# A change to a kernel

A Trainium2 kernel in raw Bass. Each change is traced through the code before it is run; then its result is given, and at the end why.

## The inputs

From the reference program:

~~~python
D_MODEL = 1024
BATCH = 1
SEQ = 512
DEPTH = 2
GRID_W = 64
CTX_LEN = 256
N_EVEN = (DEPTH + 1) // 2
N_ODD = DEPTH // 2
EPS = 1e-6
ROPE_BASE = 10000.0
RET_HEADS = 4
RET_DK = 128
RET_DV = 128
RET_CHUNK = 128
RET_QK = RET_HEADS * RET_DK
RET_VW = RET_HEADS * RET_DV
LRU_WIDTH = 512
LRU_BLOCKS = 8
LRU_BLOCK = LRU_WIDTH // LRU_BLOCKS
LRU_CONV = 4
LRU_C = 8.0
AB_SPLITS = (RET_QK, 2 * RET_QK, 2 * RET_QK + RET_VW, 2 * RET_QK + 2 * RET_VW,
             2 * RET_QK + 2 * RET_VW + LRU_WIDTH)
AB_IN = 2 * RET_QK + 2 * RET_VW + 2 * LRU_WIDTH
AB_MIX = RET_VW + LRU_WIDTH
MLA_HEADS = 16
MLA_NOPE = 64
MLA_ROPE = 32
MLA_V = 64
MLA_Q_RANK = 384
MLA_KV_RANK = 256
MLA_IN = MLA_Q_RANK + MLA_KV_RANK + MLA_ROPE
MLA_Q_BLOCK = 128
MLA_SCALE = (MLA_NOPE + MLA_ROPE) ** -0.5
MOE_GROUPS = 4
MOE_PER_GROUP = 8
MOE_EXPERTS = MOE_GROUPS * MOE_PER_GROUP
MOE_TOPK = 2
MOE_HIDDEN = 512
MOE_BLOCK = 128
kernel_name = 'hybrid_retention_rglru_mla_hmoe_dit'
~~~

The reference program's inputs, by name, type and shape:

~~~text
x: float32 [1, 512, 1024]
c: float32 [1, 1024]
ctx: float32 [1, 256, 1024]
c_ctx: float32 [1024]
ada_w: float32 [2, 1024, 6144]
ada_b: float32 [2, 6144]
norm_g: float32 [2, 2, 1024]
ab_w_in: float32 [1, 1024, 3072]
ab_w_out: float32 [1, 1024, 1024]
ret_decay_logit: float32 [1, 2, 4]
lru_conv_w: float32 [1, 4, 512]
lru_conv_b: float32 [1, 512]
lru_gate_w: float32 [1, 2, 2, 8, 64, 64]
lru_gate_b: float32 [1, 2, 2, 512]
lru_lambda: float32 [1, 2, 512]
mla_w_in: float32 [1, 1024, 672]
mla_q_norm_g: float32 [1, 384]
mla_kv_norm_g: float32 [1, 256]
mla_w_uq: float32 [1, 384, 1536]
mla_w_ukv: float32 [1, 256, 2048]
mla_w_out: float32 [1, 1024, 1024]
moe_group_w: float32 [2, 1024, 4]
moe_group_b: float32 [2, 4]
moe_expert_w: float32 [2, 1024, 32]
moe_expert_b: float32 [2, 32]
moe_w_gate: float32 [2, 32, 1024, 512]
moe_w_up: float32 [2, 32, 1024, 512]
moe_w_down: float32 [2, 32, 512, 1024]
final_norm_g: float32 [1024]
~~~

## The kernel

This version passes the check below. Parts that the changes do not touch are left out, as marked.

~~~python
import math
from contextlib import ExitStack
import numpy as np
import concourse.bass as bass
from concourse import mybir
F32 = mybir.dt.float32
I32 = mybir.dt.int32
ALU = mybir.AluOpType
ACT = mybir.ActivationFunctionType
AX = mybir.AxisListType.X
P = 128
DM = 1024
SEQ = 512
CTX = 256
TOK = CTX + SEQ
DEPTH = 2
KD = DM // P
CT = CTX // P
NT = TOK // P
# ... lines 20 to 22 left out
RH, RD = 4, 128
LW = 512
LT = LW // P
# ... lines 26 to 32 left out
G, EPG = 4, 8
E = G * EPG
HID = 512
HT_N = HID // P
CAP = P
ROUTES = G + E
BLOCKS = E + 2 * NT - 1
NONE = 4096
class Chain:
    def __init__(self, eng, sem, base=0):
        self.eng, self.sem, self.n = eng, sem, base
# ... lines 44 to 47 left out
class Scope:
    def __init__(self, nc, tag):
        self.nc, self.tag, self.stack, self.sems = nc, tag, ExitStack(), []
# ... lines 51 to 58 left out
    def sb(self, name, shape, dt=F32, side=None):
        return self.stack.enter_context(self.nc.sbuf_tensor(f"{self.tag}_{name}", shape, dt, side=side))
    def ps(self, name, shape, dt=F32):
        return self.stack.enter_context(self.nc.psum_tensor(f"{self.tag}_{name}", shape, dt))
    def sem(self, name):
        self.sems.append(self.nc.alloc_semaphore(f"{self.tag}_{name}"))
        return self.sems[-1]
# ... lines 66 to 68 left out
    V = nc.vector
# ... lines 70 to 75 left out
def constants(nc, c):
    with Scope(nc, "const") as s:
# ... lines 78 to 80 left out
        def _(pool):
            nc.gpsimd.memset(c.ident[:], 0.0).then_inc(zeroed, 1)
# ... lines 83 to 89 left out
def carve(space):
    used = [0]
    def piece(_name, shape):
        size = math.prod(shape[1:])
        part = space[:, used[0]:used[0] + size]
        used[0] += size
        if len(shape) == 3:
            return part.rearrange("p (a b) -> p a b", a=shape[1])
        if len(shape) == 4:
            return part.rearrange("p (a b c) -> p a b c", a=shape[1], b=shape[2])
        return part
    return piece
class RowNorm:
    def __init__(self, nc, c, a, s, t0, x_ready, sb):
        self.nc, self.c, self.a, self.t0, self.x_ready, self.T = nc, c, a, t0, x_ready, NT - t0
        T = self.T
        self.g = sb("ng", [P, DM])
        self.junk = sb("njunk", [P, DM])
        self.ms, self.root, self.rstd, self.tmp = (s.sb(n, [P, T]) for n in ("nms", "nroot", "nrstd", "ntmp"))
        self.eps = s.sb("neps", [P, 1])
        self.g_ready, self.eps_set, self.sq_done, self.root_done = (
            s.sem(n) for n in ("norm_g_ready", "norm_eps_set", "norm_sq_done", "norm_root_done"))
    def square(self, act, t):
        nc, col = self.nc, slice(t, t + 1)
        if t == 0:
            act.wait_ge(self.eps_set, 1)
        self.x_ready(act, t)
        nc.scalar.activation(self.junk[:], self.c.X[:, self.t0 + t, :], ACT.Square,
                             accum_out=self.ms[:, col]).then_inc(self.sq_done, 1)
        act.wait_ge(self.sq_done, t + 1)
        nc.scalar.activation(self.root[:, col], self.ms[:, col], ACT.Sqrt, scale=1.0 / DM,
                             bias=self.eps[:]).then_inc(self.root_done, 1)
    def inverse(self, dve, link, t):
        col = slice(t, t + 1)
# ... lines 124 to 188 stand in the diff
            V.memset(self.eps[:], EPS).then_inc(self.eps_set, 1)
        dve.wait_ge(self.g_ready, 16)
        dve.wait_ge(self.m_ready, 16 * len(self.streams))
        for st in self.streams:
# ... lines 193 to 235 stand in the diff
    link(V.tensor_tensor(tmp, rstd, rstd, ALU.mult))
    link(V.tensor_tensor(tmp, tmp, ms, ALU.mult))
    link(V.tensor_scalar(tmp, tmp, -0.5, 1.5, ALU.mult, ALU.add))
    link(V.tensor_tensor(rstd, rstd, tmp, ALU.mult))
# ... lines 240 to 243 left out
def load_rows(eng, c, a, ready):
    for t in range(NT):
        rows = a["ctx"][0, t * P:(t + 1) * P, :] if t < CT else a["x"][0, (t - CT) * P:(t - CT + 1) * P, :]
        eng.dma_start(c.X[:, t, :], rows).then_inc(ready[t], 16)
def ab_project(nc, c, a, k, hT, rows, u, yT, space):
    with Scope(nc, "abp") as s:
        S = 2
        RB = 3
# ... lines 252 to 255 left out
        NB = NC + 4 * LT
        NL = NB + 2 * LT
        laid = s.sb("laid", [NL, P])
# ... lines 259 to 265 left out
        RI = s.sb("ri", [P, 4 * TOK])
        R, I = ([RI[:, (2 * n + i) * TOK:(2 * n + i + 1) * TOK] for i in range(2)] for n in range(2))
# ... lines 268 to 291 left out
        scale, shift = s.sb("scale", [P, 2, KD]), s.sb("shift", [P, 2, KD])
        eps = s.sb("eps", [P, 1])
        ms, root, rstd, tmp = (s.sb(n, [P, NT]) for n in ("ms", "root", "rstd", "tmp"))
        ps = [s.ps(f"ps{i}", [P, 512]) for i in range(RB)]
# ... lines 296 to 302 left out
        w_ready = [s.sem(f"w_ready{i}") for i in range(S)]
# ... lines 304 to 339 left out
        def load_bias(eng, r, buf, ready):
            l, cols = ada_columns(r)
# ... lines 342 to 344 left out
        def _(sp):
# ... lines 346 to 349 left out
            def ada_chunk(r, kk, buf, ready):
                l, cols = ada_columns(r)
# ... lines 352 to 355 left out
            def clear_slots(b):
                lo = 0 if b >= E else P // 8
# ... lines 358 to 376 left out
            for i in range(len(groups)):
# ... lines 378 to 382 left out
                for n in range(len(ADA_AT)):
                    if ADA_AT[n] == i:
# ... lines 385 to 388 left out
                        if n % KD == KD - 1:
                            r = 1 + n // KD
                            l, cols = ada_columns(r)
# ... lines 392 to 669 left out
    def __init__(self, sync, early, gpsimd, vector, scalar, done):
        self.sync, self.early, self.gpsimd, self.vector, self.scalar, self.done = sync, early, gpsimd, vector, scalar, done
def small_tables(nc, a, k, s, lam, take, dm):
# ... lines 673 to 678 left out
        s.sem(n) for n in ("ready", "io", "e_in", "e_out", "tchain", "lg_ready", "xi_done", "dm_done", "dcols"))
# ... lines 680 to 700 left out
        link = Chain(dve, chain)
        V = nc.vector
# ... lines 703 to 720 left out
        link(V.scalar_tensor_tensor(out=k.sp[:], in0=acc[:], scalar=2.0, in1=z[:], op0=ALU.mult, op1=ALU.add))
# ... lines 722 to 729 left out
    def scalar(act):
# ... lines 731 to 735 left out
        for d in range(2):
            for h in range(RH):
                lg = k.lg[:, d * RH + h:d * RH + h + 1]
# ... lines 739 to 741 left out
def retention(nc, c, a, k, rows, qT, kT, w, w_ready, gate, gate_ready, ms):
    ORDER = (list(range(NT)), list(range(CT))[::-1] + list(range(CT, NT))[::-1])
    with Scope(nc, "ret") as s:
        vz = [s.sb(f"vz{d}", [P, RH, RD]) for d in range(2)]
        st = s.sb("st", [P, 2, NT, RH, RD])
# ... lines 747 to 822 left out
        def _(act):
            for t in range(NT):
                act.wait_ge(trq, t + 1)
                nc.scalar.copy(qT[:, :, t * P:(t + 1) * P], tq[:]).then_inc(evq, 1)
                act.wait_ge(trk, t + 1)
                nc.scalar.copy(kT[:, :, t * P:(t + 1) * P], tk[:]).then_inc(evk, 1)
            nc.scalar.activation(rows[:, 3], rows[:, 3], ACT.Silu).then_inc(tail, 1)
            for t in range(NT):
                act.wait_ge(o_done, t + 1)
                nc.scalar.copy(rows[:, 0, t, :].rearrange("p (h e) -> p h e", h=RH), op[t % 2][:]).then_inc(o_ev, 1)
        @block.vector
        def _(dve):
# ... lines 835 to 852 left out
            for t in range(NT):
                if t >= 2:
                    dve.wait_ge(o_done, t - 1)
                for d in range(2):
                    V.tensor_tensor(qx[t % 2][d][:], qT[:, :, t * P:(t + 1) * P], k.XI[:, d], ALU.mult).then_inc(qx_done, 1)
                dve.wait_ge(sc, t + 1)
                V.tensor_tensor(sT[t % 2][:], sp_[t % 2][:], k.DT[:], ALU.mult).then_inc(sc_ev, 1)
                if t >= 2:
# ... lines 861 to 867 stand in the diff
        used = carve(rows[:, 0].rearrange("p t n -> p (t n)"))
        tmp = [used(f"tmp{i}", [P, 512]) for i in range(2)]
        root, rstd, tm = (s.sb(n, [P, NT * RH]) for n in ("root", "rstd", "tm"))
        tp = [s.ps(f"tp{i}", [P, RH, P]) for i in range(2)]
        ps = [s.ps(f"ps{i}", [P, 512]) for i in range(4)]
        chain, root_done, r_done, tr, tr_ev, mm, x_done = (
# ... lines 874 to 883 stand in the diff
        def _(sp):
            norm.load(sp)
            norm.load_router(sp)
            ew.load_early(sp)
            norm.store(sp)
        @block.scalar
        def _(act):
            act.wait_ge(norm.eps_set, 1)
            nc.scalar.activation(root[:], ms[:], ACT.Sqrt, scale=1.0 / RD, bias=norm.eps[:]).then_inc(root_done, 1)
            for t in range(NT):
# ... lines 894 to 903 stand in the diff
            V = nc.vector
            V.memset(norm.eps[:], EPS).then_inc(norm.eps_set, 1)
            dve.wait_ge(root_done, 1)
            rms_rows(V, link, rstd[:], root[:], ms[:], tm[:], RD)
            for t in range(NT):
                link(V.tensor_tensor(ret[:, t].rearrange("p (h e) -> p h e", e=RD),
                                     ret[:, t].rearrange("p (h e) -> p h e", e=RD),
                                     rstd[:, t * RH:(t + 1) * RH, None].to_broadcast([P, RH, RD]), ALU.mult))
                V.tensor_tensor(ret[:, t], ret[:, t], sg[:, t], ALU.mult).then_inc(r_done, 1)
            norm.prepare(dve, eps=False)
# ... lines 914 to 930 stand in the diff
                t, half = divmod(n, 2)
                if n >= 4:
                    pe.wait_ge(x_done, n - 3)
                for j in range(RH, KD):
                    nc.tensor.matmul(ps[n % 4][:], yT[:, j - RH, t * P:(t + 1) * P], w[:, j, half * 512:(half + 1) * 512],
                                     start=(j == RH), stop=False)
            def retained(n):
                t, half = divmod(n, 2)
                pe.wait_ge(tr_ev, t + 1)
# ... lines 940 to 942 left out
                last.then_inc(mm, 1)
            pe.wait_ge(w_ready, 16)
            for n in range(4):
                recurrent(n)
            for t in range(NT):
                pe.wait_ge(r_done, t + 1)
                if t >= 2:
                    pe.wait_ge(tr_ev, t - 1)
                for h in range(RH):
                    last = nc.tensor.transpose(tp[t % 2][:, h, :], ret[:, t, h * RD:(h + 1) * RD], c.ident[:])
                last.then_inc(tr, 1)
            for t in range(NT):
                for n in (2 * t, 2 * t + 1):
# ... lines 956 to 978 stand in the diff
                     .to_broadcast([P, DM])).then_inc(ready, 16)
def ab_layer(nc, c, a, k):
    with Scope(nc, "ab") as s:
        rows = s.sb("rows", [P, 4, NT, QK])
        yT = s.sb("yT", [P, LT, TOK])
        space = s.sb("w", [P, KD * DM])
        with Scope(nc, "abh") as s2:
            u = s2.sb("u", [P, LT, U_LEN])
            ab_project(nc, c, a, k, c.hT, rows, u, yT, space)
        w = space[:].rearrange("p (k n) -> p k n", k=KD)
        gate = s.sb("gate", [P, 2, DM])
        ms = s.sb("ms", [P, NT * RH])
        w_ready = s.sem("w_ready")
        gate_ready = s.sem("gate_ready")
# ... lines 993 to 999 stand in the diff
    QD = NOPE + ROPE
    HALF = TOK // 2
    RB = 6
    with Scope(nc, "mlain") as s:
        w, wq, wkv, q = k.w_in, k.wq, k.wkv, k.q
        take = carve(k.QT[:].rearrange("p h n -> p (h n)"))
        p = take("p", [P, L, QR])
        junk = take("junk", [P, QR])
        ta, tb = (take(n, [P, AH, ROPE // 2]) for n in ("ta", "tb"))
        ka, kb = (t.rearrange("p h n -> p (h n)")[:, 0:L * ROPE // 2].rearrange("p (t n) -> p t n", t=L) for t in (ta, tb))
        krT = k.KT[:, 0, :]
        g = s.sb("g", [P, (QR + KVR) // P])
        NK = NT
        ms, root, rstd, tmp = (s.sb(n, [P, NK + L]) for n in ("ms", "root", "rstd", "tmp"))
        eps = s.sb("eps", [P, 1])
        cs = s.sb("cs", [P, 2, L, ROPE // 2])
        ps = [s.ps(f"ps{i}", [P, 512]) for i in range(RB)]
        tp = [s.ps(f"tp{i}", [P, 4, P]) for i in range(2)]
        g_ready, mm, sq, root_done, chain, rows_done, tr, tr_ev, set_, rot, kr_done = (s.sem(n) for n in (
            "g_ready", "mm", "sq", "root_done", "chain", "rows_done", "tr", "tr_ev", "set", "rot", "kr_done"))
        evs = [s.sem("ev_act"), s.sem("ev_dve")]
# ... lines 1021 to 1029 left out
        def evicted(eng, i):
            eng.wait_ge(evs[i % 2], i // 2 + 1)
        def copy_out(eng_copy, eng_scale, i, kind, x, b):
            bank = ps[i % RB]
# ... lines 1034 to 1059 left out
        def _(pe):
            wv = wkv[:].rearrange("p k (h two n) -> p k h two n", two=2, n=VD)
            def group(i):
                kind, x, b = groups[i]
                bank = ps[i % RB]
# ... lines 1065 to 1110 left out
        def _(act):
# ... lines 1112 to 1115 left out
            def square(n, rows, width):
                nc.scalar.activation(junk[:, 0:width], rows, ACT.Square, accum_out=ms[:, n:n + 1]).then_inc(sq, 1)
                act.wait_ge(sq, n + 1)
# ... lines 1119 to 1137 left out
        def _(dve):
# ... lines 1139 to 1145 left out
            def inverse(n, lo, hi, width):
                cols = slice(lo, hi)
                dve.wait_ge(root_done, n)
                rms_rows(V, link, rstd[:, cols], root[:, cols], ms[:, cols], tmp[:, cols], width)
# ... lines 1150 to 1194 left out
def attention(nc, c, a, k):
    L = NT - CT
# ... lines 1197 to 1200 left out
    R = 3
    QN = 2 * P
    KEYS = (1, 2, 2, 1)
    with Scope(nc, "att") as s:
# ... lines 1205 to 1211 left out
        tp = [s.ps(f"tp{i}", [P, 3, P]) for i in range(2)]
        pv = [s.ps(f"pv{i}", [P, 512]) for i in range(2)]
        sc_done, mx, ex, inv_done, scaled, tr, ev_a, ev_d, pv_done, o_done = (
# ... lines 1215 to 1266 left out
        def _(act):
            def evict(n):
# ... lines 1269 to 1271 left out
                nc.scalar.copy(place(n)[:, 0:3, :], tp[0][:]).then_inc(ev_a, 1)
            def output(g):
                j, half = GROUPS[g]
                act.wait_ge(pv_done, g + 1)
                nc.scalar.copy(k.QT[:, j, half * QN:(half + 1) * QN], pv[g % 2][:, 0:QN]).then_inc(o_done, 1)
            for n in range(N):
                act.wait_ge(mx, n + 1)
                if n >= R:
                    act.wait_ge(tr, 2 * (n - R) + 2)
                nc.scalar.activation(pr[n % R].rearrange("p (b m) -> p b m", b=2), sc[n % 2][:, :, 0:HALF], ACT.Exp, bias=nmax[:, n % R:n % R + 1],
                                     accum_out=tot[:, n % R:n % R + 1]).then_inc(ex, 1)
# ... lines 1283 to 1290 left out
        def _(dve):
            V = nc.vector
            def maximum(n):
                dve.wait_ge(sc_done, n + 1)
                if n >= R:
                    dve.wait_ge(ex, n - R + 1)
                V.tensor_reduce(nmax[:, n % R:n % R + 1], sc[n % 2][:, :, 0:HALF], mybir.AxisListType.XY,
                                ALU.max, negate=True).then_inc(mx, 1)
            def scale(n):
                i = slice(n % R, n % R + 1)
                dve.wait_ge(ex, n + 1)
                V.reciprocal(inv[:, i], tot[:, i]).then_inc(inv_done, 1)
                dve.wait_ge(inv_done, n + 1)
                V.tensor_scalar(pr[n % R], pr[n % R], inv[:, i], None, ALU.mult).then_inc(scaled, 1)
            def evict(n):
# ... lines 1306 to 1308 left out
                V.tensor_copy(place(n)[:, 3:6, :], tp[1][:]).then_inc(ev_d, 1)
# ... lines 1310 to 1317 left out
def mla_output(nc, c, a, k, ew):
    L = NT - CT
    with Scope(nc, "mlao") as s:
        w = k.wo
        oT = k.QT[:, 0:KD, :]
        tmp = [k.cqT[:, i, :] for i in range(2)]
        ps = [s.ps(f"ps{i}", [P, 512]) for i in range(4)]
# ... lines 1325 to 1333 stand in the diff
            norm.load(sp)
            norm.load_router(sp)
            ew.load_early(sp)
            norm.store(sp)
        @block.tensor
        def _(pe):
            pe.wait_ge(k.wo_ready, 16)
            for n in range(2 * L):
                t, half = divmod(n, 2)
                if n >= 4:
                    pe.wait_ge(x_done, n - 3)
                for j in range(KD):
# ... lines 1346 to 1382 stand in the diff
    k.KT = k.held.sb("KT", [P, AH, TOK], side="right")
    k.cqT = s.sb("cqT", [P, QR // P, SEQ])
    k.ckT = s.sb("ckT", [P, KVR // P, TOK])
    k.V = k.held.sb("V", [P, NT, AH * VD], side="right")
# ... lines 1387 to 1394 left out
def mla_layer(nc, c, a, k):
    L = NT - CT
    with Scope(nc, "mlak") as s:
        k.gate = s.sb("gate", [P, 1, DM])
# ... lines 1399 to 1405 left out
        with Scope(nc, "mlawo") as s1:
# ... lines 1407 to 1409 left out
            ew = ExpertWeights(nc, a, 1, [("g", 0), ("u", 0), ("d", 0), ("g", 1)])
            mla_output(nc, c, a, k, ew)
    return ew
class Routing:
    def __init__(self, gpsimd, tensor, vector, listed):
        self.gpsimd, self.tensor, self.vector, self.listed = gpsimd, tensor, vector, listed
def routing(nc, c, layer, t0, r, s, take, take_low, banks):
    T = NT - t0
    OVB = T * 2 - 1
    STEPS = T - 1
    NB = E + OVB
# ... lines 1421 to 1442 left out
    lps = banks[2][:, 0:NB]
    io_ready, limit_set, m_done, pos_done, chain, hots_done, list_done, listed = (
        s.sem(n) for n in ("io_ready", "limit_set", "m_done", "pos_done", "rchain", "hots_done", "list_done", "listed"))
    def gpsimd(pool):
        def index(out, pattern, base, mult=0):
# ... lines 1448 to 1476 left out
    def vector(dve):
        link = Chain(dve, chain)
        V = nc.vector
# ... lines 1480 to 1493 left out
        link(V.scalar_tensor_tensor(out=e8[3], in0=e8[1], scalar=-1e30, in1=e8[0], op0=ALU.mult, op1=ALU.add))
# ... lines 1495 to 1498 left out
        V.tensor_tensor(both.rearrange("p t e -> p (t e)"), pick[:, 0, :], pick[:, 1, :], ALU.add).then_inc(m_done, 1)
# ... lines 1500 to 1518 left out
        link(V.scalar_tensor_tensor(out=starts, in0=starts, scalar=float(E - 1), in1=ioE,
                                    op0=ALU.add, op1=ALU.subtract))
        of_expert(starts, start)
        link(V.scalar_tensor_tensor(out=blk, in0=nb, scalar=0.0, in1=start, op0=ALU.is_gt, op1=ALU.mult))
# ... lines 1523 to 1530 left out
        link(V.scalar_tensor_tensor(out=row, in0=nb, scalar=-float(CAP), in1=pos, op0=ALU.mult, op1=ALU.add))
        for k in range(2):
            half = slice(k * T, (k + 1) * T)
            V.tensor_tensor(row_hot[:, half, :], iop[:, None, :].to_broadcast([P, T, P]),
                            row[:, half, None].to_broadcast([P, T, P]), ALU.is_equal).then_inc(hots_done, 1)
        link(V.scalar_tensor_tensor(out=r.slot[:, 0:2 * T], in0=blk, scalar=float(CAP), in1=row,
                                    op0=ALU.mult, op1=ALU.add))
# ... lines 1538 to 1545 left out
        V.tensor_scalar(r.tok[:, 0:NB], lps, float(NONE), limit[:, 0:1], ALU.add, ALU.min).then_inc(listed, 1)
    return Routing(gpsimd, tensor, vector, listed)
SLOTS = 3
class ExpertWeights:
    def __init__(self, nc, a, layer, early):
        self.a, self.layer, self.early = a, layer, early
        self.scope = Scope(nc, f"moew{layer}").__enter__()
# ... lines 1553 to 1558 stand in the diff
            shape = [P, HT_N, DM] if kind == "d" else [P, KD, HID]
            self.buf[kind, q] = self.scope.sb(f"w{kind}{q}", shape, side="right")
    def place_rest(self):
        self.rest = [(kind, q) for q in range(SLOTS) for kind in "gud" if (kind, q) not in self.early]
        self.place(self.rest)
        self.g, self.u, self.d = ([self.buf[kind, q] for q in range(SLOTS)] for kind in "gud")
    def load(self, sp, kind, e, q):
        if kind == "d":
            src = self.a["moe_w_down"][self.layer].rearrange("e (k p two) n -> e p k (two n)", p=P, two=2)[bass.ds(e, 1)]
# ... lines 1568 to 1579 left out
class Further:
    def __init__(self, sync, gpsimd, tensor, scalar, vector):
        self.sync, self.gpsimd, self.tensor, self.scalar, self.vector = sync, gpsimd, tensor, scalar, vector
def further_blocks(nc, c, a, layer, t0, r, s, buf, before):
    T = NT - t0
    OVB = T * 2 - 1
    wg, wu, wd, idx, spare, xg, xT, sg, h, hT, y, xps, gps, ups, hps, yps = buf
    w_ready, idx_done, x_ready, xtr, xt, gu, sg_done, h_done, htr, ht, down, y_done, stored = (
        s.sem(n) for n in ("m_w_ready", "m_idx_done", "m_x_ready", "m_xtr", "m_xt", "m_gu", "m_sg_done", "m_h_done",
                           "m_htr", "m_ht", "m_down", "m_y_done", "m_stored"))
# ... lines 1590 to 1595 left out
    def sync(sp):
        num = asked(sp)
        with sp.If(num > 0):
            before.weights(sp)
            with sp.Fori(0, OVB) as b:
                with sp.If(b < num):
                    e = sp.value_load(r.more[0:1, bass.ds(b, 1)], min_val=0, max_val=E - 1)
                    sp.dma_start(wg[:], wg_e[bass.ds(e, 1)].rearrange("o p k n -> (o p) k n")).then_inc(w_ready, 16)
                    sp.dma_start(wu[:], wu_e[bass.ds(e, 1)].rearrange("o p k n -> (o p) k n")).then_inc(w_ready, 16)
                    sp.dma_start(wd[:], wd_e[bass.ds(e, 1)].rearrange("o p k n -> (o p) k n")).then_inc(w_ready, 16)
                    sp.wait_ge(y_done, b + 1)
                    sp.dma_start(ys[bass.ds(b + E, 1)].rearrange("o p n -> (o p) n"), y[:]).then_inc(stored, 16)
# ... lines 1608 to 1654 left out
    def vector(dve):
        num = asked(dve)
        with dve.If(num > 0):
            before.stores(dve)
            with dve.Fori(0, OVB) as b:
                with dve.If(b < num):
# ... lines 1661 to 1664 left out
                    nc.vector.tensor_tensor(h[:], sg[:], ups[:], ALU.mult).then_inc(h_done, 1)
                    dve.wait_ge(htr, b + 1)
                    nc.vector.tensor_copy(hT[:], hps[:]).then_inc(ht, 1)
# ... lines 1668 to 1671 left out
class Before:
    def __init__(self, weights, rows, stores):
        self.weights, self.rows, self.stores = weights, rows, stores
def experts(nc, c, a, layer, t0, r, w):
    with Scope(nc, f"exp{layer}") as s:
        S = len(w.g)
# ... lines 1678 to 1683 left out
        spare = s.sb("spare", [1, 1])
# ... lines 1685 to 1690 left out
        hT = take("hT", [P, HT_N, P])
# ... lines 1692 to 1697 left out
        route = routing(nc, c, layer, t0, r, s, carve(space[:, S * DM:]), carve(y_space[:]),
                        (gps, ups, hps[:].rearrange("p k n -> p (k n)"), yps[1][:]))
        x_ready = [s.sem(f"x_ready{i}") for i in range(S)]
        y_free = [s.sem(f"y_free{i}") for i in range(S)]
        (gu_used, d_used, idx_done, xg_set, xg_free, xt_act, xt_dve, xtr, sg_done, h_done, htr, ht_done,
# ... lines 1703 to 1708 stand in the diff
        def all_turned(pool):
            pool.wait_ge(xtr, E)
        def all_stored(dve):
            dve.wait_ge(y_free[0], 16 * (len(range(0, E, S)) + 1))
        more = further_blocks(nc, c, a, layer, t0, r, s,
                              (w.g[0], w.u[0], w.d[0], idx[0], spare, xg[0], xT, sg, h, hT, y[0], xps, gps, ups, hps, yps),
# ... lines 1715 to 1743 left out
        def sized(eng, rows, work):
            with eng.If(rows > H):
                work(P)
            with eng.Else():
                with eng.If(rows > Q):
                    work(H)
                with eng.Else():
# ... lines 1751 to 1756 stand in the diff
            w.load(sp, *w.rest[-1], S - 1)
            def gate_up(n, q):
                sp.wait_ge(gu_used, n + 1)
# ... lines 1760 to 1776 left out
        def _(pool):
            route.gpsimd(pool)
            nc.gpsimd.memset(spare[:], 0.0)
# ... lines 1780 to 1785 stand in the diff
                    nc.gpsimd.indirect_dma_start(xg[q][0:rows, :], None, c.h_rows[:, :],
                                                 bass.IndirectOffsetOnAxis(index[0:rows], 0), bounds_check=TOK - 1,
                                                 oob_is_err=False).then_inc(x_ready[q], 16)
                by_rows(pool, n, work)
            def turn(n, q):
# ... lines 1791 to 1793 left out
                nc.gpsimd.tensor_tensor(spare[:], spare[:], spare[:], ALU.add)
# ... lines 1795 to 1805 left out
        def _(pe):
            route.tensor(pe)
            pe.wait_ge(route.listed, 1)
            def x_transposes(n, q, i):
                pe.wait_ge(x_ready[q], i * 16 + 16)
# ... lines 1811 to 1815 left out
            def up(n, q, i, rows):
# ... lines 1817 to 1820 left out
                pe.wait_ge(h_done, n + 1)
# ... lines 1822 to 1995 left out
def combine(nc, c, a, layer, t0, r, prefetch=None):
    T = NT - t0
# ... lines 1998 to 2001 left out
        weighed, x_done, chain = s.sem("weighed"), s.sem("x_done"), s.sem("chain")
        gate = s.sb("gate", [P, 1 if t0 else 2, DM])
# ... lines 2004 to 2007 left out
        norm = FinalNorm(nc, c, a, s, t0, tile_done)
# ... lines 2009 to 2074 left out
    T = NT
    layer = 0
# ... lines 2077 to 2080 left out
        gate = s.sb("gate", [P, 2, DM])
        gs, ex = s.sb("gs", [P, T]), s.sb("ex", [P, T])
        turn = [s.sb(f"turn{i}", [P, P]) for i in range(2)]
        laid = s.sb("laid", [5 * KD, P])
        cols = s.sb("cols", [P, 5, KD])
        tp = [s.ps(f"tp{i}", [P, 4, P]) for i in range(4)]
# ... lines 2087 to 2093 left out
        norm = RowNorm(nc, c, a, s, 0, lambda eng, t: eng.wait_ge(x_done, t + 1), s.sb)
# ... lines 2095 to 2171 left out
            def inverse(t):
                col = slice(t, t + 1)
                dve.wait_ge(norm.root_done, t + 1)
                V.reciprocal(norm.rstd[:, col], norm.root[:, col]).then_inc(inverted, 1)
# ... lines 2176 to 2255 left out
    def __init__(self, nc, c, a, s, t0, x_ready):
        super().__init__(nc, c, a, s, t0, x_ready, s.sb)
        self.o = s.sb("o", [P, self.T, DM])
        self.o_done, self.stored = s.sem("o_done"), s.sem("stored")
# ... lines 2260 to 2270 left out
    def scale(self, dve, link, t):
        self.inverse(dve, link, t)
        self.nc.vector.scalar_tensor_tensor(out=self.o[:, t, :], in0=self.c.X[:, self.t0 + t, :],
                                            scalar=self.rstd[:, t:t + 1], in1=self.g[:],
                                            op0=ALU.mult, op1=ALU.mult).then_inc(self.o_done, 1)
    def shift(self, pool, t):
        pass
    transpose = first_half = shift
    def second_half(self, eng, t, copy):
        pass
# ... lines 2281 to 2283 left out
    c.mods = nc.dram_tensor("mods", (2, DEPTH, 6 * DM), F32, kind="Internal").ap()
    c.h_rows = nc.dram_tensor("h_rows", (TOK, DM), F32, kind="Internal").ap()
# ... lines 2286 to 2288 left out
        c.X = s.sb("X", [P, NT, DM])
        c.hT = s.sb("hT", [P, KD, TOK])
        c.lg = s.sb("lg", [P, NT, ROUTES])
        c.ident, c.ones, c.before = (s.sb(n, [P, P]) for n in ("ident", "ones", "before"))
        c.x_ready = s.sem("x_ready")
# ... lines 2294 to 2296 left out
            k.sp = s1.sb("sp", [P, 2 * RH + 2 * LT])
            k.lg = s1.sb("lg", [P, 2 * RH])
            k.zeta, k.dec = s1.sb("zeta", [P, 2, RH]), s1.sb("dec", [P, 2, RH])
            k.XI = s1.sb("XI", [P, 2, RH, P])
            k.DT = s1.sb("DT", [P, RH, P])
# ... lines 2302 to 2342 left out
~~~

## The check

Each version is built for the chip and then run in the instruction-level simulator with its race detector on. The run must end, and the outputs must be finite and agree with the reference within bounds. A version can fail by a data race, a semaphore race, a deadlock, NaN or inf, wrong values, a read of memory that it has not written, or a refusal by the build. The simulator fills memory that was never written with NaN and refuses most reads of bytes that still belong to an earlier tile.

## Change 1, to the kernel above

~~~diff
--- before.py
+++ after.py
@@ -124,65 +124,103 @@
         dve.wait_ge(self.root_done, t + 1)
         refined_rsqrt(self.nc, link, self.rstd[:, col], self.root[:, col], self.ms[:, col], self.tmp[:, col])
 class NormModulate(RowNorm):
-    def __init__(self, nc, c, a, s, layer, sub, t0, x_ready, h_out=None, sb=None, hT_free=None,
-                 pairs=1, logits=None):
-        sb = sb or s.sb
-        super().__init__(nc, c, a, s, t0, x_ready, sb)
-        self.layer, self.sub, self.h_out, self.hT_free = layer, sub, h_out, hT_free
-        self.HB = 2
+    def __init__(self, nc, c, a, s, layer, sub, t0, x_half, h_out, h_stored, sb, logits, side):
+        super().__init__(nc, c, a, s, t0, lambda eng, t: x_half(eng, t, 1), sb)
+        self.layer, self.sub, self.h_out, self.x_half, self.h_stored = layer, sub, h_out, x_half, h_stored
+        self.HB = len(h_stored)
         self.streams = range(1 if t0 else 2)
-        self.mb = sb("nmb", [P, len(self.streams), 2, DM])
+        S = len(self.streams)
+        self.mb = sb("nmb", [P, S, 2, DM])
         self.h = sb("nh", [P, self.HB, DM])
-        self.pairs = pairs
-        self.tp = [s.ps(f"ntp{i}", [P, 4, P]) for i in range(2 * pairs)]
-        if logits is not None:
-            self.lps = logits
-            self.rw = sb("nrw", [P, KD, ROUTES])
-            self.rb = sb("nrb", [P, ROUTES])
-            self.rw_ready, self.lg_done, self.lg_out = (s.sem(n) for n in ("rw_ready", "lg_done", "lg_out"))
-        self.m_ready, self.m_done, self.scaled, self.h_done, self.tr_done, self.ev_act, self.ev_dve = (
-            s.sem(n) for n in ("norm_m_ready", "norm_m_done", "norm_scaled", "norm_h_done", "norm_tr_done", "norm_ev_act", "norm_ev_dve"))
-        self.h_stored = [s.sem(f"norm_h_stored{i}") for i in range(self.HB)]
+        self.tp = [s.ps(f"ntp{i}", [P, 4, P]) for i in range(2)]
+        self.lps, self.side = logits, side
+        self.rw = sb("nrw", [P, KD, ROUTES])
+        self.rws = sb("nrws", [P, S, KD, ROUTES])
+        self.rb = sb("nrb", [P, ROUTES])
+        self.rbs = sb("nrbs", [P, S, ROUTES])
+        self.laid = sb("nlaid", [P, P])
+        self.cols = sb("ncols", [P, 2 * S + 1, KD])
+        (self.m_ready, self.m_done, self.scaled, self.h_done, self.tr_done, self.ev_act, self.ev_dve, self.rw_ready,
+         self.laid_ready, self.cols_tr, self.cols_set, self.spread, self.shift_done, self.rws_set, self.lg_done,
+         self.lg_out, self.last_h) = (s.sem(n) for n in (
+             "norm_m_ready", "norm_m_done", "norm_scaled", "norm_h_done", "norm_tr_done", "norm_ev_act", "norm_ev_dve",
+             "rw_ready", "norm_laid_ready", "norm_cols_tr", "norm_cols_set", "norm_spread", "norm_shift_done",
+             "norm_rws_set", "lg_done", "lg_out", "norm_last_h"))
+    def stream(self, t):
+        return 1 if self.t0 + t < CT else 0
     def load(self, sp):
-        self.load_gains(sp)
-        self.load_shift_scale(sp)
-    def load_gains(self, sp):
-        sp.dma_start(self.g[:], self.a["norm_g"][self.layer, self.sub:self.sub + 1, :]
+        mods, layer, lo = self.c.mods, self.layer, self.sub * 3 * DM
+        for st in self.streams:
+            sp.dma_start(self.laid[2 * st * KD:(2 * st + 2) * KD, :],
+                         mods[st, layer, lo:lo + 2 * DM].rearrange("(k p) -> k p", p=P)).then_inc(self.laid_ready, 16)
+        S = len(self.streams)
+        sp.dma_start(self.laid[2 * S * KD:(2 * S + 1) * KD, :],
+                     self.a["norm_g"][layer, self.sub].rearrange("(k p) -> k p", p=P)).then_inc(self.laid_ready, 16)
+        sp.dma_start(self.g[:], self.a["norm_g"][layer, self.sub:self.sub + 1, :]
                      .to_broadcast([P, DM])).then_inc(self.g_ready, 16)
-    def load_shift_scale(self, sp):
         for st in self.streams:
             sp.dma_start(self.mb[:, st].rearrange("p r n -> p (r n)"),
-                         self.c.mods[st, self.layer:self.layer + 1, self.sub * 3 * DM:(self.sub * 3 + 2) * DM]
-                         .to_broadcast([P, 2 * DM])).then_inc(self.m_ready, 16)
+                         mods[st, layer:layer + 1, lo:lo + 2 * DM].to_broadcast([P, 2 * DM])).then_inc(self.m_ready, 16)
     def load_router(self, sp):
         a, layer = self.a, self.layer
         sp.dma_start(self.rw[:, :, 0:G], a["moe_group_w"][layer].rearrange("(k p) n -> p k n", p=P)).then_inc(self.rw_ready, 16)
         sp.dma_start(self.rw[:, :, G:], a["moe_expert_w"][layer].rearrange("(k p) n -> p k n", p=P)).then_inc(self.rw_ready, 16)
         sp.dma_start(self.rb[:, 0:G], a["moe_group_b"][layer:layer + 1, :].to_broadcast([P, G])).then_inc(self.rw_ready, 16)
         sp.dma_start(self.rb[:, G:], a["moe_expert_b"][layer:layer + 1, :].to_broadcast([P, E])).then_inc(self.rw_ready, 16)
+    def turn_columns(self, pe):
+        R = (2 * len(self.streams) + 1) * KD
+        pe.wait_ge(self.laid_ready, 16 * (len(self.streams) + 1))
+        self.nc.tensor.transpose(self.side[:, 0:R], self.laid[0:R, :], self.c.ident[0:R, 0:R]).then_inc(self.cols_tr, 1)
+    def router_columns(self, dve):
+        V, S = self.nc.vector, len(self.streams)
+        dve.wait_ge(self.cols_tr, 1)
+        V.tensor_copy(self.cols[:].rearrange("p a k -> p (a k)"), self.side[:, 0:(2 * S + 1) * KD]).then_inc(self.cols_set, 1)
+        dve.wait_ge(self.cols_set, 1)
+        for st in self.streams:
+            V.scalar_tensor_tensor(out=self.cols[:, 2 * st + 1, :], in0=self.cols[:, 2 * st + 1, :], scalar=1.0,
+                                   in1=self.cols[:, 2 * S, :], op0=ALU.add, op1=ALU.mult).then_inc(self.cols_set, 1)
+            V.tensor_copy(self.h[:, st, :].rearrange("p (k n) -> p k n", k=KD),
+                          self.cols[:, 2 * st, :, None].to_broadcast([P, KD, P])).then_inc(self.spread, 1)
+        dve.wait_ge(self.cols_set, 1 + S)
+        dve.wait_ge(self.rw_ready, 64)
+        for st in self.streams:
+            V.tensor_tensor(self.rws[:, st], self.rw[:], self.cols[:, 2 * st + 1, :, None].to_broadcast([P, KD, ROUTES]),
+                            ALU.mult).then_inc(self.rws_set, 1)
+    def shift_rows(self, pe):
+        S = len(self.streams)
+        pe.wait_ge(self.spread, S)
+        pe.wait_ge(self.rw_ready, 64)
+        for st in self.streams:
+            for k in range(KD):
+                last = self.nc.tensor.matmul(self.side[:, st * ROUTES:(st + 1) * ROUTES], self.h[:, st, k * P:(k + 1) * P],
+                                             self.rw[:, k, :], start=(k == 0), stop=(k == KD - 1))
+            last.then_inc(self.shift_done, 1)
+    def router_bias(self, dve):
+        S = len(self.streams)
+        dve.wait_ge(self.shift_done, S)
+        self.nc.vector.tensor_tensor(self.rbs[:], self.side[:, 0:S * ROUTES].rearrange("p (s n) -> p s n", s=S),
+                                     self.rb[:, None, :].to_broadcast([P, S, ROUTES]), ALU.add).then_inc(self.rws_set, 1)
+        dve.wait_ge(self.rws_set, S + 1)
     def logits(self, pe, t):
-        if t == 0:
-            pe.wait_ge(self.rw_ready, 64)
-        pe.wait_ge(self.ev_act, t + 1)
-        pe.wait_ge(self.ev_dve, t + 1)
-        for k in range(KD):
-            last = self.nc.tensor.matmul(self.lps[:, t, :], self.c.hT[:, k, t * P:(t + 1) * P], self.rw[:, k, :],
-                                         start=(k == 0), stop=(k == KD - 1))
+        st = self.stream(t)
+        pe.wait_ge(self.rws_set, len(self.streams))
+        if t >= 1:
+            pe.wait_ge(self.lg_out, t)
+        for half in range(2):
+            pe.wait_ge(self.ev_dve if half else self.ev_act, t + 1)
+            for k in range(4 * half, 4 * half + 4):
+                last = self.nc.tensor.matmul(self.lps[:, t, :], self.c.hT[:, k, t * P:(t + 1) * P], self.rws[:, st, k, :],
+                                             start=(k == 0), stop=(k == KD - 1))
         last.then_inc(self.lg_done, 1)
-    def logits_out(self, dve):
-        dve.wait_ge(self.rw_ready, 64)
-        dve.wait_ge(self.lg_done, self.T)
-        self.nc.vector.tensor_tensor(self.c.lg[:, 0:self.T, :], self.lps,
-                                     self.rb[:, None, :].to_broadcast([P, self.T, ROUTES]), ALU.add).then_inc(self.lg_out, 1)
+    def logits_out(self, dve, t):
+        dve.wait_ge(self.lg_done, t + 1)
+        self.nc.vector.scalar_tensor_tensor(out=self.c.lg[:, t, :], in0=self.lps[:, t, :], scalar=self.rstd[:, t:t + 1],
+                                            in1=self.rbs[:, self.stream(t), :], op0=ALU.mult, op1=ALU.add).then_inc(self.lg_out, 1)
     def store(self, sp):
-        if self.h_out is None:
-            return
         for t in range(self.T):
-            sp.wait_ge(self.h_done, t + 1)
+            sp.wait_ge(self.h_done, t + 1) if t + 1 < self.T else sp.wait_ge(self.last_h, 1)
             sp.dma_start(self.h_out[(self.t0 + t) * P:(self.t0 + t + 1) * P, :],
                          self.h[:, t % self.HB, :]).then_inc(self.h_stored[t % self.HB], 16)
-        for i in range(self.HB):
-            sp.wait_ge(self.h_stored[i], 16 * (self.T // self.HB))
     def prepare(self, dve, eps=True):
         V = self.nc.vector
         if eps:
@@ -193,43 +231,32 @@
             V.scalar_tensor_tensor(out=self.mb[:, st, 1, :], in0=self.mb[:, st, 1, :], scalar=1.0,
                                    in1=self.g[:], op0=ALU.add, op1=ALU.mult).then_inc(self.m_done, 1)
         dve.wait_ge(self.m_done, len(self.streams))
-    def scale(self, dve, link, t):
-        self.inverse(dve, link, t)
-        st = 1 if self.t0 + t < CT else 0
+    def scale(self, dve, t):
         if t >= self.HB:
-            dve.wait_ge(self.tr_done, 2 * (t - self.HB) + 2)
-            if self.h_out is not None:
-                dve.wait_ge(self.h_stored[t % self.HB], 16 * (t // self.HB))
+            dve.wait_ge(self.h_stored[t % self.HB], 16 * (t // self.HB))
         self.nc.vector.scalar_tensor_tensor(out=self.h[:, t % self.HB, :], in0=self.c.X[:, self.t0 + t, :],
-                                            scalar=self.rstd[:, t:t + 1], in1=self.mb[:, st, 1, :],
+                                            scalar=self.rstd[:, t:t + 1], in1=self.mb[:, self.stream(t), 1, :],
                                             op0=ALU.mult, op1=ALU.mult).then_inc(self.scaled, 1)
-    def shift(self, pool, t):
-        st = 1 if self.t0 + t < CT else 0
-        pool.wait_ge(self.scaled, t + 1)
+    def shift(self, eng, add, t):
+        eng.wait_ge(self.scaled, t + 1)
         h = self.h[:, t % self.HB, :]
-        self.nc.gpsimd.tensor_add(h, h, self.mb[:, st, 0, :]).then_inc(self.h_done, 1)
-    def bank(self, t, half):
-        return self.tp[2 * (t % self.pairs) + half]
+        add(h, h, self.mb[:, self.stream(t), 0, :], ALU.add).then_inc(self.h_done if t + 1 < self.T else self.last_h, 1)
     def transpose(self, pe, t):
-        pe.wait_ge(self.h_done, t + 1)
         for half in range(2):
-            if t >= self.pairs:
-                pe.wait_ge(self.ev_dve if half else self.ev_act, t - self.pairs + 1)
+            self.x_half(pe, t, half)
+            if t >= 1:
+                pe.wait_ge(self.ev_dve if half else self.ev_act, t)
             for j in range(4):
                 k = 4 * half + j
-                last = self.nc.tensor.transpose(self.bank(t, half)[:, j, :], self.h[:, t % self.HB, k * P:(k + 1) * P],
+                last = self.nc.tensor.transpose(self.tp[half][:, j, :], self.c.X[:, self.t0 + t, k * P:(k + 1) * P],
                                                 self.c.ident[:])
             last.then_inc(self.tr_done, 1)
     def first_half(self, act, t):
-        if t == 0 and self.hT_free:
-            self.hT_free(act)
         act.wait_ge(self.tr_done, 2 * t + 1)
-        self.nc.scalar.copy(self.c.hT[:, 0:4, t * P:(t + 1) * P], self.bank(t, 0)[:]).then_inc(self.ev_act, 1)
-    def second_half(self, eng, t, copy=None):
-        if t == 0 and self.hT_free:
-            self.hT_free(eng)
-        eng.wait_ge(self.tr_done, 2 * t + 2)
-        (copy or self.nc.vector.tensor_copy)(self.c.hT[:, 4:8, t * P:(t + 1) * P], self.bank(t, 1)[:]).then_inc(self.ev_dve, 1)
+        self.nc.scalar.copy(self.c.hT[:, 0:4, t * P:(t + 1) * P], self.tp[0][:]).then_inc(self.ev_act, 1)
+    def second_half(self, dve, t):
+        dve.wait_ge(self.tr_done, 2 * t + 2)
+        self.nc.vector.tensor_copy(self.c.hT[:, 4:8, t * P:(t + 1) * P], self.tp[1][:]).then_inc(self.ev_dve, 1)
 def rms_rows(V, link, rstd, root, ms, tmp, width):
     link(V.reciprocal(rstd, root))
     link(V.tensor_scalar(ms, ms, 1.0 / width, EPS, ALU.mult, ALU.add))
@@ -861,7 +888,7 @@
                     sum_squares(t - 2)
             for t in range(NT - 2, NT):
                 sum_squares(t)
-def ab_output(nc, c, a, gate, rows, yT, w, w_ready, ms, ew):
+def ab_output(nc, c, a, k, gate, rows, yT, w, w_ready, ms, ew):
     with Scope(nc, "abo") as s:
         rT = rows[:, 2].rearrange("p t n -> p (t n)").rearrange("p (h n) -> p h n", h=RH)
         sg = rows[:, 3]
@@ -874,10 +901,13 @@
             s.sem(n) for n in ("chain", "root_done", "r_done", "tr", "tr_ev", "mm", "x_done"))
         logits = tp[0][:].rearrange("p h n -> p (h n)")[:, 0:NT * ROUTES].rearrange("p (t n) -> p t n", t=NT)
         spare = carve(rows[:, 1].rearrange("p t n -> p (t n)"))
-        homes = {"nh": spare, "ng": spare, "njunk": used}
-        norm = NormModulate(nc, c, a, s, 0, 1, 0, lambda eng, t: eng.wait_ge(x_done, 2 * t + 2), c.h_rows,
-                            lambda name, shape: homes.get(name, s.sb)(name, shape),
-                            logits=logits)
+        over_xi = carve(k.XI[:].rearrange("p d h n -> p (d h n)"))
+        over_dt = carve(k.DT[:].rearrange("p h n -> p (h n)"))
+        homes = {"nh": spare, "ng": spare, "njunk": used, "nrw": over_xi, "nrws": over_xi, "nlaid": over_xi,
+                 "nrb": over_dt, "nrbs": over_dt, "ncols": over_dt}
+        norm = NormModulate(nc, c, a, s, 0, 1, 0, lambda eng, t, half: eng.wait_ge(x_done, 2 * t + half + 1), c.h_rows,
+                            ew.h_stored, lambda name, shape: homes.get(name, s.sb)(name, shape), logits,
+                            tp[1][:].rearrange("p h n -> p (h n)"))
         block = s.block()
         ret = rows[:, 0]
         @block.sync
@@ -894,10 +924,11 @@
                 act.wait_ge(tr, t + 1)
                 nc.scalar.copy(rT[:, :, t * P:(t + 1) * P], tp[t % 2][:]).then_inc(tr_ev, 1)
             for t in range(NT):
-                norm.square(act, t)
                 if t >= 1:
                     norm.first_half(act, t - 1)
-            norm.first_half(act, NT - 1)
+                if t + 1 == NT:
+                    norm.first_half(act, t)
+                norm.square(act, t)
         @block.vector
         def _(dve):
             link = Chain(dve, chain)
@@ -914,17 +945,26 @@
             dve.wait_ge(c.x_ready, 16 * NT)
             for t in range(NT):
                 if t >= 1:
-                    norm.scale(dve, link, t - 1)
-                add_gated(nc, dve, link, c, gate, t, 0, ps, tmp, mm, x_done)
+                    norm.inverse(dve, link, t - 1)
+                    norm.scale(dve, t - 1)
+                add_gated(nc, dve, link, c, gate, t, 0, ps, tmp, mm, x_done, 0)
                 if t >= 1:
                     norm.second_half(dve, t - 1)
-            norm.scale(dve, link, NT - 1)
+                add_gated(nc, dve, link, c, gate, t, 0, ps, tmp, mm, x_done, 1)
+                if t == 0:
+                    norm.router_columns(dve)
+                    norm.router_bias(dve)
+                if t >= 1:
+                    norm.logits_out(dve, t - 1)
             norm.second_half(dve, NT - 1)
-            norm.logits_out(dve)
+            norm.inverse(dve, link, NT - 1)
+            norm.logits_out(dve, NT - 1)
+            norm.scale(dve, NT - 1)
+            norm.shift(dve, V.tensor_tensor, NT - 1)
         @block.gpsimd
         def _(pool):
-            for t in range(NT):
-                norm.shift(pool, t)
+            for t in range(NT - 1):
+                norm.shift(pool, nc.gpsimd.tensor_tensor, t)
         @block.tensor
         def _(pe):
             def recurrent(n):
@@ -956,23 +996,23 @@
                     if n >= 4:
                         recurrent(n)
                     retained(n)
+                    if n % 2 == 0 and t >= 1:
+                        norm.transpose(pe, t - 1)
+                if t == 0:
+                    pe.wait_ge(tr_ev, NT)
+                    norm.turn_columns(pe)
+                    norm.shift_rows(pe)
                 if t >= 1:
-                    norm.transpose(pe, t - 1)
-                if t == 2:
-                    pe.wait_ge(tr_ev, NT)
-                if t >= 2:
-                    norm.logits(pe, t - 2)
-            norm.logits(pe, NT - 2)
+                    norm.logits(pe, t - 1)
             norm.transpose(pe, NT - 1)
             norm.logits(pe, NT - 1)
-def add_gated(nc, dve, link, c, gate, t, t0, ps, tmp, mm, x_done):
+def add_gated(nc, dve, link, c, gate, t, t0, ps, tmp, mm, x_done, half):
     st = 1 if t0 + t < CT else 0
-    for half in range(2):
-        n = 2 * t + half
-        cols = slice(half * 512, (half + 1) * 512)
-        dve.wait_ge(mm, n + 1)
-        link(nc.vector.tensor_tensor(tmp[n % 2][:], ps[n % len(ps)][:], gate[:, st, cols], ALU.mult))
-        nc.vector.tensor_tensor(c.X[:, t0 + t, cols], c.X[:, t0 + t, cols], tmp[n % 2][:], ALU.add).then_inc(x_done, 1)
+    n = 2 * t + half
+    cols = slice(half * 512, (half + 1) * 512)
+    dve.wait_ge(mm, n + 1)
+    link(nc.vector.tensor_tensor(tmp[n % 2][:], ps[n % len(ps)][:], gate[:, st, cols], ALU.mult))
+    nc.vector.tensor_tensor(c.X[:, t0 + t, cols], c.X[:, t0 + t, cols], tmp[n % 2][:], ALU.add).then_inc(x_done, 1)
 def load_gates(sp, c, gate, ready, layer, sub, streams):
     for st in range(streams):
         sp.dma_start(gate[:, st], c.mods[st, layer:layer + 1, (sub * 3 + 2) * DM:(sub * 3 + 3) * DM]
@@ -993,7 +1033,7 @@
         qT, kT = c.hT[:, 0:RH, :], c.hT[:, RH:2 * RH, :]
         retention(nc, c, a, k, rows, qT, kT, w, w_ready, gate, gate_ready, ms)
         ew = ExpertWeights(nc, a, 0, [("g", 0), ("u", 0)])
-        ab_output(nc, c, a, gate, rows, yT, w, w_ready, ms, ew)
+        ab_output(nc, c, a, k, gate, rows, yT, w, w_ready, ms, ew)
     return ew
 def mla_inputs(nc, c, a, hT, k):
     L = NT - CT
@@ -1325,9 +1365,11 @@
         mm, x_done, chain = (s.sem(n) for n in ("mm", "x_done", "chain"))
         logits = s.ps("logits", [P, L, ROUTES])[:]
         spare = carve(k.QT[:, AH // 2:].rearrange("p h n -> p (h n)"))
-        norm = NormModulate(nc, c, a, s, 1, 1, CT, lambda eng, t: eng.wait_ge(x_done, 2 * t + 2), c.h_rows,
-                            lambda name, shape: spare(name, shape) if name in ("nmb", "nh") else s.sb(name, shape),
-                            logits=logits)
+        small = carve(k.ckT[:].rearrange("p a n -> p (a n)"))
+        homes = {"nmb": spare, "nh": spare, "nrws": small, "nlaid": small, "nrbs": small, "ncols": small}
+        side = s.ps("side", [P, 512])
+        norm = NormModulate(nc, c, a, s, 1, 1, CT, lambda eng, t, half: eng.wait_ge(x_done, 2 * t + half + 1), c.h_rows,
+                            ew.h_stored, lambda name, shape: homes.get(name, s.sb)(name, shape), logits, side[:])
         block = s.block()
         @block.sync
         def _(sp):
@@ -1346,37 +1388,49 @@
                     last = nc.tensor.matmul(ps[n % 4][:], oT[:, j, t * P:(t + 1) * P], w[:, j, half * 512:(half + 1) * 512],
                                             start=(j == 0), stop=(j == KD - 1))
                 last.then_inc(mm, 1)
+                if half == 0 and t >= 1:
+                    norm.transpose(pe, t - 1)
+                if n == 1:
+                    norm.turn_columns(pe)
+                    norm.shift_rows(pe)
                 if half and t >= 1:
-                    norm.transpose(pe, t - 1)
-                if half and t >= 2:
-                    norm.logits(pe, t - 2)
-            norm.logits(pe, L - 2)
+                    norm.logits(pe, t - 1)
             norm.transpose(pe, L - 1)
             norm.logits(pe, L - 1)
         @block.scalar
         def _(act):
             for t in range(L):
-                norm.square(act, t)
                 if t >= 1:
                     norm.first_half(act, t - 1)
-            norm.first_half(act, L - 1)
+                if t + 1 == L:
+                    norm.first_half(act, t)
+                norm.square(act, t)
         @block.vector
         def _(dve):
             link = Chain(dve, chain)
             norm.prepare(dve)
             for t in range(L):
                 if t >= 1:
-                    norm.scale(dve, link, t - 1)
-                add_gated(nc, dve, link, c, k.gate, t, CT, ps, tmp, mm, x_done)
+                    norm.inverse(dve, link, t - 1)
+                    norm.scale(dve, t - 1)
+                add_gated(nc, dve, link, c, k.gate, t, CT, ps, tmp, mm, x_done, 0)
                 if t >= 1:
                     norm.second_half(dve, t - 1)
-            norm.scale(dve, link, L - 1)
+                add_gated(nc, dve, link, c, k.gate, t, CT, ps, tmp, mm, x_done, 1)
+                if t == 0:
+                    norm.router_columns(dve)
+                    norm.router_bias(dve)
+                if t >= 1:
+                    norm.logits_out(dve, t - 1)
             norm.second_half(dve, L - 1)
-            norm.logits_out(dve)
+            norm.inverse(dve, link, L - 1)
+            norm.logits_out(dve, L - 1)
+            norm.scale(dve, L - 1)
+            norm.shift(dve, nc.vector.tensor_tensor, L - 1)
         @block.gpsimd
         def _(pool):
-            for t in range(L):
-                norm.shift(pool, t)
+            for t in range(L - 1):
+                norm.shift(pool, nc.gpsimd.tensor_tensor, t)
 def mla_buffers(s):
     k = Box()
     k.held = Scope(s.nc, "mlakv").__enter__()
@@ -1553,6 +1607,7 @@
         self.buf = {}
         self.gu_ready = [self.scope.sem(f"gu_ready{i}") for i in range(SLOTS)]
         self.d_ready = [self.scope.sem(f"d_ready{i}") for i in range(SLOTS)]
+        self.h_stored = [self.scope.sem(f"h_stored{i}") for i in range(2)]
         self.place(early)
     def place(self, pieces):
         for kind, q in pieces:
@@ -1703,6 +1758,9 @@
          y_act, y_dve) = (s.sem(n) for n in (
              "gu_used", "d_used", "idx_done", "xg_set", "xg_free", "xt_act", "xt_dve", "xtr", "sg_done",
              "h_done", "htr", "ht_done", "y_act", "y_dve"))
+        def rows_stored(eng):
+            for stored in w.h_stored:
+                eng.wait_ge(stored, 16 * ((NT - t0) // 2))
         def all_used(sp):
             sp.wait_ge(gu_used, E)
             sp.wait_ge(d_used, E)
@@ -1751,6 +1809,7 @@
                     work(Q)
         @block.sync
         def _(sp):
+            rows_stored(sp)
             for kind, q in w.rest[:-1]:
                 w.load(sp, kind, q, q)
             sp.wait_ge(x_ready[0], 16)
@@ -1780,6 +1839,7 @@
             for x in xg:
                 nc.gpsimd.memset(x, 0.0).then_inc(xg_set, 1)
             pool.wait_ge(xg_set, S)
+            rows_stored(pool)
             pool.wait_ge(route.listed, 1)
             def gather(n, q, index):
                 def work(rows):
~~~

### Trace

1. The hunks, in order.
   - `NormModulate`: `tp` is two banks and `h` has two slots. New buffers are `rws`, `rbs`, `laid`, `cols`; new semaphores are `laid_ready`, `cols_tr`, `cols_set`, `spread`, `shift_done`, `rws_set`, `last_h`. The transposes read `c.X` instead of `h`. The logits use scaled router weights, then `rstd` and `rbs`. The final waits on `h_stored` leave `store`.
   - `scale`, `shift`, `transpose` and the two halves: new waits in `transpose`, and the last shift moves to the Vector engine.
   - `ab_output`: carves over `k.XI` and `k.DT`, side bank `tp[1]`, reordered engine loops.
   - `add_gated`: one half per call. The `ab_layer` call passes `k`.
   - `mla_output`: carves over `k.ckT`, new bank `side`, reordered loops.
   - `ExpertWeights`: holds `h_stored`. `experts`: `rows_stored` on sync and gpsimd.

2. Sizes. `k.XI` has 2*4*128 = 1024 floats; `nrw` 288 + `nrws` 576 + `nlaid` 128 = 992. `k.DT` has 512; 36 + 72 + 40 = 148. `rows[:, 1]` has 3072; `nh` 2048 + `ng` 1024 = 3072. In mla, `ckT` has 2*768 = 1536; 288 + 128 + 36 + 24 = 476. The second half of `QT` has 8*512 = 4096; `nmb` 2048 + `nh` 2048. All fit. PSUM in ab is 2 + 4 + 2 = 8 banks, in mla 4 + 1 + 1 + 2 = 8. The semaphore tuple has 17 names on both sides.

3. Is the column path right? With S = 2, `laid` rows 0..15, 16..31 and 32..39 come from three DMAs, and PE waits for 48. The transpose takes [40,128] with a 40x40 identity to `side[:, 0:40]`. `cols[:, 2*st]` is shift and `cols[:, 2*st+1]` is scale, matching `mb` order. The copy increments `cols_set` to 1 and the engine waits for it. The gains bring it to 3, waited as `1 + S`, and `rw_ready` 64 precedes `rws`. No unfenced same-engine read of `cols` remains.

4. Can the shift matmuls overwrite `side` while Vector reads it? They wait `spread` >= 2; the spread copies are issued only after `cols_set` >= 1, when the read has completed. The two groups share the bank, but the first is complete before the second `start`, so clearing the bits, as the Trainium skill's PSUM page describes, loses nothing. The output is sum over p of shift[p] times `rw`, repeated on all rows: the wanted bias. `router_bias` waits `shift_done` 2, and `rws_set` 3 before use.

5. `h` also carries the spread columns. `scale(0)` overwrites slot 0 after `router_bias` on the same engine, whose `shift_done` wait proves that PE has read both slots. Closed.

6. Banks shared with ret transposes: logits live in `tp[0]` and side in `tp[1]`. PE waits `tr_ev` >= 6 before `turn_columns`, so ScalarE has evacuated both. `logits(t)` waits `lg_out` >= t, so Vector reads and PE writes of that bank alternate. The middle `ev_act`/`ev_dve` wait inside a group does not touch its bits.

7. Does the ab ordering deadlock?
   - t=0: PE issues `retained(0)`, `retained(1)`, reaching mm 2. Vector adds both halves, x_done 2, then waits `cols_tr`, which PE gives. Spread, shift and bias follow.
   - t=1: `retained(2)`, `transpose(0)` needing x_done 1 and 2, `retained(3)`, then `logits(0)`. Vector needs root_done 1 from `square(0)`, mm 3, tr_done 2, mm 4, then lg_done 1; ScalarE does `first_half(0)` before `square(1)`, giving ev_act 1.
   - t=2: `recurrent(4)` wants x_done 1; `transpose(1)` wants x_done 3 and 4 and evictions 1; all are produced earlier.
   - t=5: `transpose(4)`, `logits(4)`, then `transpose(5)` wanting x_done 12. Vector reaches that after root_done 5. ScalarE does `first_half(5)` at tr_done 11, then `square(5)`, root_done 6. Vector then does `second_half`, `inverse`, `logits_out`; `logits(5)` wants lg_out 5, present. No cycle.

8. The mla loop, L = 4. At n=1 the columns and shift follow mm 2. At n=2 comes `transpose(0)`, at n=3 `logits(0)`. The order matches step 7; `n - 3` waits are 1..4 while x_done already covers them. T = 4 is even.

9. Stores. For T=6, h_done counts 5 from gpsimd, and the sixth shift increments `last_h`, which the last store waits for. `scale(2)` waits slot 0 >= 16 and `scale(5)` slot 1 >= 32; the third store on a slot is issued only after that wait, so increments do not mix. The last shift waits `scaled` 6 on Vector. `tensor_tensor` on gpsimd has SBUF operands only.

10. Logit value: `hT` now holds raw X transposed. (X times rw*(1+scale)*g) times rstd plus shift·rw plus rb equals the old logits. Gathered rows come from `h_rows`, still modulated. `hT` is not shown to be read afterwards as modulated data.

11. The removed waits: the last stores may still read `nh` and write `h_rows` when the block ends. Who touches these bytes next? Gathers follow `rows_stored(pool)`: 16*(6//2) = 48 per slot, three stores each; in mla 32, two each. Both match. Further blocks on gpsimd come after this.

12. The `nh` bytes are freed when the scope ends, while gpsimd memsets `xg` and routing writes before any such wait. Do these overlap? Nine expert tiles of 16 KiB on the right take 144 KiB; the skill's SBUF page gives about 208 KiB usable, leaving 64 KiB left. X, hT and small constants take about 50.4 KiB, so left-side expert buffers end by 64 KiB. In ab, `nh` starts past that base plus XI/DT 6 KiB plus 12 KiB of `rows[:, 0]`, about 69 KiB. In mla it is 24 KiB into `QT`, about 74 KiB or more. Both lie where late weight tiles go, and the weight loads printed are on sync, after `rows_stored(sp)`. The exact layout lines are left out, but this bound keeps early writers away. The early tiles were placed while `nh` was alive, so they are disjoint.

13. `h_stored` belongs to the `moew` scope, so it is not cleared with the output scope. It is waited in the expert block by sync and gpsimd. Every other DMA semaphore of the norm is waited in full (48, 16, 32, 64).

14. No fault was found. The riskiest new access is the late store from `nh` into `h_rows` across the block end, closed by `rows_stored(sp)` as the first sync line and `rows_stored(pool)` before the gathers. The forecast is a pass, with residual risk in the unseen placement.

Verdict before the run: it passes the check (chance of passing: 82 in 100).

### Result

The version passed the check. It also gave the right result on a Trainium2 chip.

## Why change 1 passed

A near version failed with a semaphore race:

~~~text
SemaphoreRace: DVE (I-2573) increments semaphore 125:abo_norm_h_done from 5 to 6 and is not ordered after SP (I-2302)'s wait for it >= 5, which can be met by Pool (I-2585) (incremented it to 5) and also by this update: on hardware the wait may pass after either.
~~~

From that version to this one:

~~~diff
--- before.py
+++ after.py
@@ -143,8 +143,8 @@
         (self.m_ready, self.m_done, self.scaled, self.h_done, self.tr_done, self.ev_act, self.ev_dve, self.rw_ready,
          self.laid_ready, self.cols_tr, self.cols_set, self.spread, self.shift_done, self.rws_set, self.lg_done,
-         self.lg_out) = (s.sem(n) for n in (
+         self.lg_out, self.last_h) = (s.sem(n) for n in (
              "norm_m_ready", "norm_m_done", "norm_scaled", "norm_h_done", "norm_tr_done", "norm_ev_act", "norm_ev_dve",
              "rw_ready", "norm_laid_ready", "norm_cols_tr", "norm_cols_set", "norm_spread", "norm_shift_done",
-             "norm_rws_set", "lg_done", "lg_out"))
+             "norm_rws_set", "lg_done", "lg_out", "norm_last_h"))
     def stream(self, t):
         return 1 if self.t0 + t < CT else 0
@@ -219,5 +219,5 @@
     def store(self, sp):
         for t in range(self.T):
-            sp.wait_ge(self.h_done, t + 1)
+            sp.wait_ge(self.h_done, t + 1) if t + 1 < self.T else sp.wait_ge(self.last_h, 1)
             sp.dma_start(self.h_out[(self.t0 + t) * P:(self.t0 + t + 1) * P, :],
                          self.h[:, t % self.HB, :]).then_inc(self.h_stored[t % self.HB], 16)
@@ -241,5 +241,5 @@
         eng.wait_ge(self.scaled, t + 1)
         h = self.h[:, t % self.HB, :]
-        add(h, h, self.mb[:, self.stream(t), 0, :], ALU.add).then_inc(self.h_done, 1)
+        add(h, h, self.mb[:, self.stream(t), 0, :], ALU.add).then_inc(self.h_done if t + 1 < self.T else self.last_h, 1)
     def transpose(self, pe, t):
         for half in range(2):
~~~

The easiest place to break is the row-store handshake. The last `norm.shift` now runs on the Vector engine, while `for t in range(NT - 1)` leaves the first five to Pool. Two engines therefore finish rows that SP stores.

In the near version both incremented `h_done`. The message shows DVE's increment from 5 to 6 unordered after SP's wait for >= 5, which Pool's fifth increment should meet. Before its last shift, Vector waits for `scaled` (its own count) and, in `scale(5)`, for `h_stored[1]` >= 32. That proves row 3 stored, not that Pool finished row 4 or that SP passed its fifth wait. DVE's increment could then be the fifth, and SP could store row 4 from slot 0 before its shift is added (not run on a chip).

Here `.then_inc(self.h_done if t + 1 < self.T else self.last_h, 1)` keeps `h_done` to Pool alone, and `sp.wait_ge(self.last_h, 1)` gates the last store on Vector alone. Each wait then has one possible source. The rule comes from the message: an increment that could also meet a wait must be ordered after that wait or after the increments that the wait counted. `T` is 6 in `ab_output` and 4 in `mla_output`; the same lines serve both.

The trace in hindsight. The forecast was right. Step 9 touched the deciding point: `h_done` gets five increments from gpsimd and `last_h` gets the sixth. It recorded the split without asking what a shared counter would allow, and step 14 named the late store across the block end as riskiest instead. Recounted: 17 semaphore names, eight PSUM banks in each block, 992 of 1024 and 148 of 512 floats, 48 or 32 per `h_stored` slot. The pass settles the doubts on deadlock (steps 7 and 8) and removed waits (step 11) for the checked run. Step 10 on later readers of `hT`, step 11 on the further blocks' place and step 12 on where buffers lie rest partly on left-out lines.

To carry over. When a change moves one iteration of a producer loop to another engine, check every wait on the loop's semaphore for an increment from the new engine that could arrive early and stand in for the old engine's. An order or a separate semaphore excludes it.
